# A change to a kernel

A Trainium2 kernel in raw Bass. Each change is traced through the code before it is run; then its result is given, and at the end why.

## The inputs

From the reference program:

~~~python
D_MODEL = 1024
BATCH = 1
SEQ = 256
DEPTH = 1
HEAD_DIM = 64
DSA_GROUPS = ((128, 1), (512, 4), (2048, 16))
DSA_HEADS_PER_GROUP = 4
DSA_HEADS = DSA_HEADS_PER_GROUP * len(DSA_GROUPS)
MOBA_HEADS = 8
MOBA_BLOCK = 256
MOBA_TOPK = 3
MOBA_Q_CHUNK = 64
D_FF = ((8 * D_MODEL // 3 + 127) // 128) * 128
DSA_WIDTH = DSA_HEADS * HEAD_DIM
MOBA_WIDTH = MOBA_HEADS * HEAD_DIM
DSA_OUT = DSA_HEADS_PER_GROUP * HEAD_DIM
IN_WIDTH = 3 * DSA_WIDTH + 3 * MOBA_WIDTH + 2 * D_MODEL
EPS = 1e-6
NEG = -1e30
f32 = jnp.float32
DEPTH_2 = 2
N_Q_A = 16
N_KV_A = 2
GROUP_A = N_Q_A // N_KV_A
WINDOW = 128
BLOCK = 128
N_H_B = 16
ROT_DIM = HEAD_DIM // 4
ROPE_THETA = 500000.0
D_FF_2 = -(-8 * D_MODEL // (3 * 256)) * 256
N_MIXERS = 2
N_A = (DEPTH_2 + 1) // 2
N_B = DEPTH_2 // 2
QKV_A = (N_Q_A + 2 * N_KV_A) * HEAD_DIM
QKV_B = 3 * N_H_B * HEAD_DIM
_drawn_inputs = setup_inputs
def setup_inputs(seed=0):
    out = dict(first_inputs(seed))
    for name, value in second_inputs(seed + 1).items():
        if name != "x":
            out[name + "_2"] = value
    return out
def setup_inputs(seed=0):
    import zlib
    import numpy as np
    out = dict(_drawn_inputs(seed))
    spreads = {}
    factors = {'norm_ffn1': 5.695,
     'norm_mix': 6.612,
     'norm_ffn2': 7.26,
     'norm_final': 2.768,
     'ada_b_2': 3.764,
     'norm1_g_2': 4.204,
     'q_norm_a_2': 8.0,
     'k_norm_a_2': 8.0,
     'sinks_a_2': 32.297,
     'norm2_g_2': 6.08}
    for name, (base, spread) in spreads.items():
        noise = np.random.default_rng([zlib.crc32(name.encode()), seed]).standard_normal(out[name].shape)
        drawn = base * np.exp(spread * noise) if base else spread * noise
        out[name] = __import__('jax').numpy.asarray(drawn.astype(out[name].dtype))
    for name, factor in factors.items():
        out[name] = (out[name] * factor).astype(out[name].dtype)
    return out
~~~

## The kernel

This version passes the check below. Parts that the changes do not touch are left out, as marked.

~~~python
from contextlib import ExitStack
import numpy as np
import concourse.bass as bass
from concourse import mybir
F32 = mybir.dt.float32
F32R = mybir.dt.float32r
I32 = mybir.dt.int32
ALU = mybir.AluOpType
ACT = mybir.ActivationFunctionType
AX = mybir.AxisListType
P = 128
T = 256
D = 1024
C = D // P
# ... lines 15 to 18 left out
RING = 5
EXTRA = 2
AHEAD = 4
UNIT = 2048
HALF = D // 2
# ... lines 24 to 34 left out
BASE, TOTAL = {}, 0
# ... lines 36 to 38 left out
def plan_slots():
# ... lines 40 to 44 left out
    slot, before, count = [], [], []
# ... lines 46 to 65 left out
SLOT, HELD, LOADS = plan_slots()
EXTRA_FIRST = min(u for u in range(BASE["ffn1"], TOTAL) if SLOT[u] >= RING)
H_BASE, _t = {}, 0
for _name, _n in [("norm0", 16), ("norm1", 16), ("y1", 6), ("merged", 8), ("norm2", 16), ("norm4", 16),
                  ("y2", 4), ("norm5", 16), ("norm6", 16), ("y3", 8), ("norm7", 16)]:
    H_BASE[_name] = _t
    _t += _n
X_STAGES = ["ffn0", "w_out", "ffn1", "wo_a", "ffn2", "wo_b", "ffn3"]
X_BASE = {name: 4 * i for i, name in enumerate(X_STAGES)}
# ... lines 75 to 77 left out
ROOT = {(_n, _t): i for i, (_n, _t) in enumerate(
# ... lines 79 to 141 left out
def program(nc, inp, out):
    with ExitStack() as ctx:
        def sb(name, shape, dt=F32):
            return ctx.enter_context(nc.sbuf_tensor(name, shape, dt))
        def sem(name):
            return ctx.enter_context(nc.semaphore(name))
        ring_at = (nc.sbuf_base + 31) // 32 * 32
        raw_main = sb("raw", [P, RING, UNIT])
        lo_main = nc.alloc_sbuf_tensor_at("w_lo", [P, RING, UNIT], F32R, offset=ring_at)
        hi_main = sb("w_hi", [P, RING, UNIT], F32R)
# ... lines 152 to 156 left out
        gate = sb("gate", [P, 2, D])
# ... lines 158 to 161 left out
        cond = sb("cond", [P, C])
# ... lines 163 to 189 left out
        xn = overlay("xn", 56 * T, [P, 2, D])
# ... lines 191 to 207 left out
        raw = [raw_main[:, i, :] for i in range(RING)] + [t[:, :] for t in raw_extra]
        w_lo = [lo_main[:, i, :] for i in range(RING)] + [t[:, :] for t in lo_extra]
        w_hi = [hi_main[:, i, :] for i in range(RING)] + [t[:, :] for t in hi_extra]
        ps = ctx.enter_context(nc.psum_tensor("ps", [P, 8, 512], F32))
# ... lines 212 to 219 left out
        def half(h):
            return slice(h * HALF, (h + 1) * HALF)
        w_loaded = [sem(f"w_loaded{i}") for i in range(RING + EXTRA)]
        first_loaded = [sem(f"first_loaded{i}") for i in range(4)]
        first_hi, first_lo = sem("first_hi"), sem("first_lo")
        ada_loaded = [sem(f"ada_loaded{i}") for i in range(ADA_SLOTS)]
        hi_ready, lo_ready, unit_done = sem("hi_ready"), sem("lo_ready"), sem("unit_done")
        ada_used = sem("ada_used")
        ident_in, const_in, dist_in, mask2_in = sem("ident_in"), sem("const_in"), sem("dist_in"), sem("mask2_in")
        x_loaded, vec_loaded = [sem(f"x_loaded{i}") for i in range(2)], sem("vec_loaded")
        cond_in, sinks_in, pos_in, final_in = sem("cond_in"), sem("sinks_in"), sem("pos_in"), sem("final_in")
        gate_in = [sem(f"gate_in{i}") for i in range(2)]
        cond_ready, zero_set = sem("cond_ready"), sem("zero_set")
        x_new, x_mul, x_final = sem("x_new"), sem("x_mul"), sem("x_final")
        sq_ready, std_ready, rstd_ready, xn_ready = sem("sq_ready"), sem("std_ready"), sem("rstd_ready"), sem("xn_ready")
# ... lines 235 to 241 stand in the diff
        gates_ready, merge_a, merge_b, merge_m = sem("gates_ready"), sem("merge_a"), sem("merge_b"), sem("merge_m")
        rope_v, rope_s, rope_a = sem("rope_v"), sem("rope_s"), sem("rope_a")
        stored = sem("stored")
        A = [{n: sem(f"at_{n}") for n in ("scores", "moved", "max", "nmax", "exp", "rcp", "probs", "turned", "copied",
                                          "pv", "out")}]
        G = {n: sem(f"gq_{n}") for n in ("unit0", "square", "sum", "log", "root", "gained", "spun", "tok", "keyed", "scaled",
                                         "values", "turn", "turned", "scores", "front", "below", "sink", "exp", "flip",
                                         "copied", "pv", "den", "rec", "y", "yturn", "ones")}
        S = {n: sem(f"st_{n}") for n in ("z", "zm", "abs", "e", "ln", "sp", "c", "ex", "a", "pv", "out")}
        block = ctx.enter_context(nc.Block())
        def wait(eng, s, n):
            if n > 0:
                eng.wait_ge(s, n)
        def ffn_gate(f, p):
            return BASE[f"ffn{f}"] + (0 if p == 0 else 3 * p - 1)
# ... lines 257 to 264 stand in the diff
            if f == 0 and (p, t) == (1, 0):
                return 3
            return p if f > 0 and p < 2 else t
        def hid_count(f, p, t):
            first = {(0, 0): 0, (1, 0): 1, (0, 1): 2, (1, 1): 3} if f > 0 else {}
# ... lines 270 to 285 left out
        def _(sp):
            def load(u):
# ... lines 288 to 292 left out
                if u == BASE["ffn2"] + 1:
                    sp.wait_ge(G["turn"], 6)
                    sp.wait_ge(G["sum"], 6)
                elif u == BASE["ffn2"] + 2:
                    sp.wait_ge(G["pv"], 16)
                elif u == EXTRA_FIRST:
                    sp.wait_ge(h_lo, H_BASE["merged"] + 8)
                elif u == BASE["ffn3"] + 1:
                    sp.wait_ge(S["pv"], 8)
                wait(sp, unit_done, HELD[u] + 1)
                sp.dma_start(raw[SLOT[u]], inp["w"][u]).then_inc(w_loaded[SLOT[u]], 16)
            sp.dma_start(const[:, 0:P], inp["const"][:, 0:P]).then_inc(ident_in, 16)
            sp.dma_start(vecs[:, :], inp["vecs"]).then_inc(vec_loaded, 16)
            load(0)
            sp.dma_start(x[:, 1, :], inp["x"].rearrange("(t p) d -> p t d", p=P)[:, 1, :]).then_inc(x_loaded[1], 16)
            for u in range(1, TOTAL):
                if u == BASE["ffn1"] + 8:
                    sp.wait_ge(h_lo, H_BASE["merged"])
                    sp.dma_start(final_g[:, :], inp["final_g"].partition_broadcast(P)).then_inc(final_in, 16)
                    sp.wait_ge(A[0]["moved"], 8)
                    sp.dma_start(const[:, C_DIST:C_DIST + 2 * SEG], inp["masks"]).then_inc(mask2_in, 16)
                if u == BASE["ffn2"] + 8:
                    sp.wait_ge(x_new, X_BASE["wo_a"] + 4)
                    sp.dma_start(gate[:, 0, :], inp["ada_b"][1][2 * D:3 * D].partition_broadcast(P)) \
                        .then_inc(gate_in[0], 16)
                if u == BASE["ffn3"]:
                    sp.wait_ge(x_new, X_BASE["ffn2"] + 4)
# ... lines 320 to 329 stand in the diff
            pool.wait_ge(w_loaded[4], 16)
            for n in range(ADA_UNITS):
                q, k = n // C, n % C
                w = inp[f"ada_w_{q // 6}"].rearrange("(p k) n -> p k n", p=P)
                wait(pool, ada_used, n - ADA_SLOTS + 1)
                pool.dma_start(ada_raw[:, n % ADA_SLOTS, :], w[:, k, (q % 6) * D:(q % 6 + 1) * D]) \
                    .then_inc(ada_loaded[n % ADA_SLOTS], 16)
        @block.scalar
        def _(act):
# ... lines 339 to 341 left out
            act.dma_start(cond[:, :], inp["c"].rearrange("(p k) -> p k", k=C)).then_inc(cond_in, 16)
            def late_inputs():
# ... lines 344 to 348 left out
                for i, q in enumerate(GATE):
                    act.dma_start(gate[:, i, :], inp["ada_b"][0][q * D:(q + 1) * D].partition_broadcast(P)) \
                        .then_inc(gate_in[i], 16)
            def hi(u):
                if u >= TOTAL:
                    return
                act.wait_ge(w_loaded[SLOT[u]], LOADS[u])
                act.activation(w_hi[SLOT[u]], raw[SLOT[u]], ACT.Copy).then_inc(hi_ready, 1)
            tables = []
# ... lines 358 to 364 stand in the diff
                    act.wait_ge(x_final, 2 * t + 2)
                else:
# ... lines 367 to 372 stand in the diff
            def norm_hi(n, t, h):
                for c in range(4 * h, 4 * h + 4):
                    if n in UNSHIFTED:
                        act.wait_ge(tx_done, TX_BASE[n] + 2 * t + h + 1)
                        src = ps[:, 4 + 2 * t + h, (c % 4) * P:(c % 4 + 1) * P]
                        act.activation(h_hi_t[:, c, tok(t)], src, ACT.Copy, scale=vec_t[:, 8 * n + c:8 * n + c + 1]) \
                            .then_inc(h_hi, 1)
                    else:
                        act.wait_ge(h_mod, HM_BASE[n] + C * t + c + 1)
                        act.activation(h_hi_t[:, c, tok(t)], xn[:, t, c * P:(c + 1) * P], ACT.Copy).then_inc(h_hi, 1)
            def ffn(f, n, then):
                late = f < 2
                def silu(p, t):
                    if t == 0:
                        act.wait_ge(gu0_done, f * PAIRS + p + 1)
                    else:
                        act.wait_ge(unit_done, ffn_gate(f, p) + 2)
                    if p == 0 and late:
                        act.wait_ge(rstd_ready, ROOT[2 * f, t] + 1)
                    if p > 0:
                        act.wait_ge(hid_done, hid_count(f, p - 1, t))
                    i = ROOT[2 * f, t] if late else 0
                    act.activation(silu_g[:, t, :], ps[:, gu_bank(f, p, t), 0:T], ACT.Silu,
                                   scale=rstd[:, i:i + 1] if late else 1.0).then_inc(silu_done, 1)
                def hid_hi_of(p, cols, count):
                    act.wait_ge(hidT_done, count)
                    act.activation(hid_hi[:, p % 2, cols], ps[:, 2, cols], ACT.Copy).then_inc(hidhi_done, 1)
                def pair(p):
                    ug, ud = ffn_gate(f, p), ffn_down(f, p - 1)
                    if p > 0:
                        hid_hi_of(p - 1, slice(0, 2 * T), hidT_count(f, p - 1) + 1)
                    hi(ug + AHEAD)
                    silu(p, 0)
                    silu(p, 1)
                    hi(ug + 1 + AHEAD)
                    if p > 0:
# ... lines 409 to 415 stand in the diff
                    silu(0, 0)
                    norm_hi(n, 1, 0)
                    norm_hi(n, 1, 1)
                    hi(u0 + AHEAD)
                    silu(1, 0)
                    hi(u0 + 1 + AHEAD)
                    silu(0, 1)
                    hi(u0 + 2 + AHEAD)
                    hid_hi_of(0, slice(0, 2 * T), hidT_count(f, 0) + 1)
                    silu(1, 1)
                    hi(u0 + 3 + AHEAD)
                    hi(u0 + 4 + AHEAD)
                for p in range(2, PAIRS - 1):
                    pair(p)
# ... lines 430 to 476 left out
            def split_hi(name, src, n, s, count):
                act.wait_ge(s, count)
                for c in range(n):
                    act.activation(h_hi_t[:, y_tile(n, c), :], src(c), ACT.Copy).then_inc(h_hi, 1)
            def copy_out(stage, j, bank, tile, function=ACT.Copy):
                u = BASE[stage] + j
                act.wait_ge(unit_done, u + 1)
# ... lines 484 to 487 left out
            def copy_wide(stage, t, g, tile):
                if t == 0:
                    act.wait_ge(value_done, 2 * (stage == "qkv_b") + g + 1)
                else:
                    act.wait_ge(unit_done, BASE[stage] + 2 * g + 2)
                act.activation(qkv[:, tile:tile + 4, tok(t)], ps[:, 2 * t + g, :].rearrange("p (e n) -> p e n", e=4),
                               ACT.Copy).then_inc(proj_out, 1)
            def copy_values(stage, j, bank, tile):
                u = BASE[stage] + j
                act.wait_ge(unit_done, u + 1)
# ... lines 498 to 501 left out
            def attention(k, jobs):
                a = A[k]
                def exps(j):
                    joint, segs, _ = jobs[j]
# ... lines 506 to 661 left out
            def gqa():
# ... lines 663 to 694 left out
                def copy_probs(i):
# ... lines 696 to 699 left out
                    act.activation(prob_a[:, i % 3, 0:n, :], ps[:, bank, 0:n * P].rearrange("p (m n) -> p m n", m=n),
                                   ACT.Copy).then_inc(G["copied"], 1)
# ... lines 702 to 714 left out
                def y_hi(k):
                    t, o = k // 2, k % 2
                    act.wait_ge(G["yturn"], k + 1)
                    act.activation(h_hi_t[:, 4 * o:4 * o + 4, tok(t)], ps[:, 0, :].rearrange("p (m n) -> p m n", m=4),
                                   ACT.Copy).then_inc(h_hi, 1)
# ... lines 720 to 784 left out
                norm_root(5, 0)
                copy_probs(15)
                y_hi(3)
                norm_hi(5, 0, 0)
                norm_hi(5, 0, 1)
                hi(v0 + 6)
                hi(v0 + 7)
                norm_root(5, 1)
                load_table(ACT.Silu)
# ... lines 794 to 816 stand in the diff
            copy_wide("w_in", 0, 0, 12)
            hi(BASE["w_in"] + 4)
            copy_wide("w_in", 0, 1, 26)
            copy_wide("w_in", 1, 0, 12)
            hi(BASE["w_in"] + 5)
# ... lines 822 to 825 left out
            for n in range(PASS, 23):
                u = BASE["w_in"] + n
                if n == 22:
                    act.wait_ge(unit_done, u + 1)
# ... lines 830 to 841 left out
            for c in range(C):
                act.wait_ge(merge_m, c // 2 + 1)
                act.activation(h_hi_t[:, c, :], qkv[:, 30 + c, :], ACT.Copy).then_inc(h_hi, 1)
# ... lines 845 to 852 left out
        def _(dve):
            V = nc.vector
            def lo(u):
                if u >= TOTAL:
                    return
                dve.wait_ge(hi_ready, u + 1)
                V.tensor_tensor(w_lo[SLOT[u]], raw[SLOT[u]], w_hi[SLOT[u]].bitcast(F32), ALU.subtract) \
                    .then_inc(lo_ready, 1)
            def ada(n):
# ... lines 862 to 869 left out
                else:
                    dve.wait_ge(ada_used, n)
                    V.scalar_tensor_tensor(acc, ada_raw[:, n % ADA_SLOTS, :], cond[:, k:k + 1], acc, ALU.mult,
                                           ALU.add).then_inc(ada_used, 1)
            def mod_job(q, h):
# ... lines 875 to 883 left out
                part = slice(8 * kind + 4 * h, 8 * kind + 4 * h + 4)
# ... lines 885 to 888 left out
                V.tensor_tensor(mod[:, layer, part], mod[:, layer, part], bias, ALU.add).then_inc(mod_bias, 1)
                if kind in SCALE and h == 1:
                    which = SCALE.index(kind)
                    dve.wait_ge(mod_bias, 8 * layer + 4 * which + 4)
                    V.scalar_tensor_tensor(mod_g[:, layer, which, :], mod[:, layer, 8 * kind:8 * kind + 8], 1.0,
                                           vec_t[:, 32 + 8 * layer + 16 * which:40 + 8 * layer + 16 * which], ALU.add,
                                           ALU.mult).then_inc(modg_done, 1)
            def add_to_x(stage, t, h, factor=None, gated=None):
                last_unit = BASE[stage] + dict(STAGES)[stage] - 1
                if t == 1 and h == 1:
                    dve.wait_ge(unit_done, last_unit + 1)
                else:
                    dve.wait_ge(acc_done, ACC_BASE[stage] + 2 * t + h + 1)
                dst, src = x[:, t, half(h)], ps[:, 4 + 2 * t + h, :]
                if gated is not None:
                    i, count = gated
                    V.tensor_tensor(xn[:, t, half(h)], src, gate[:, i, half(h)], ALU.mult).then_inc(x_mul, 1)
                    dve.wait_ge(x_mul, 4 * count + 2 * t + h + 1)
                    V.tensor_tensor(dst, dst, xn[:, t, half(h)], ALU.add).then_inc(x_new, 1)
                elif factor is not None:
# ... lines 909 to 914 stand in the diff
                V.reciprocal(rstd[:, i:i + 1], std[:, i:i + 1]).then_inc(rstd_ready, 1)
                if n in LATE:
                    return
                dve.wait_ge(rstd_ready, i + 1)
                for h in range(2):
                    if n == 3:
                        if t == 0 and h == 0:
                            dve.wait_ge(final_in, 16)
                        V.scalar_tensor_tensor(x[:, t, half(h)], x[:, t, half(h)], rstd[:, i:i + 1],
                                               final_g[:, half(h)], ALU.mult, ALU.mult).then_inc(x_final, 1)
                    else:
                        V.tensor_scalar(xn[:, t, half(h)], x[:, t, half(h)], rstd[:, i:i + 1], None, ALU.mult) \
# ... lines 927 to 931 left out
            def norm_mul(n, t, h):
                gain, shift = shifted[n]
                dve.wait_ge(tx_done, TX_BASE[n] + 2 * t + h + 1)
                for c in range(4 * h, 4 * h + 4):
                    V.tensor_scalar(xn[:, t, c * P:(c + 1) * P], turned_x(t, h, c), gain[:, c:c + 1], shift[:, c:c + 1],
                                    ALU.mult, ALU.add).then_inc(h_mod, 1)
            def norm_sub(n, t, h):
                for c in range(4 * h, 4 * h + 4):
                    dve.wait_ge(h_hi, h_count(n, t, c))
                    V.tensor_tensor(h_lo_t[:, c, tok(t)], xn[:, t, c * P:(c + 1) * P],
                                    h_hi_t[:, c, tok(t)].bitcast(F32), ALU.subtract).then_inc(h_lo, 1)
            def norm_lo(n, t, h):
                if n not in UNSHIFTED:
# ... lines 945 to 952 stand in the diff
            def ffn(f, n, then, factor=None, gated=None):
                late = f < 2
                def hidden(p, t):
                    i = ROOT[2 * f, t] if late else 0
                    if t == 0:
                        dve.wait_ge(gu0_done, f * PAIRS + p + 1)
                    else:
                        dve.wait_ge(unit_done, ffn_gate(f, p) + 2)
                    dve.wait_ge(silu_done, hid_count(f, p, t))
                    if p > 1:
                        dve.wait_ge(hidT_done, hidT_count(f, p - 2) + 1)
                    up = ps[:, gu_bank(f, p, t), T:2 * T]
                    if late:
                        V.scalar_tensor_tensor(hid[:, p % 2, t, :], up, rstd[:, i:i + 1], silu_g[:, t, :],
                                               ALU.mult, ALU.mult).then_inc(hid_done, 1)
                    else:
                        V.tensor_tensor(hid[:, p % 2, t, :], silu_g[:, t, :], up, ALU.mult).then_inc(hid_done, 1)
                def hid_lo_of(p, cols, count):
                    dve.wait_ge(hidhi_done, count)
                    V.tensor_tensor(hid_lo[:, p % 2, cols], ps[:, 2, cols], hid_hi[:, p % 2, cols].bitcast(F32),
                                    ALU.subtract).then_inc(hidlo_done, 1)
# ... lines 974 to 976 left out
                def pair(p):
                    ug, ud = ffn_gate(f, p), ffn_down(f, p - 1)
                    units = ada_of_pair(f * PAIRS + p)
                    if p > 0:
                        hid_lo_of(p - 1, slice(0, 2 * T), hidT_count(f, p - 1) + 1)
                    lo(ug + AHEAD)
                    hidden(p, 0)
                    hidden(p, 1)
                    for k in units[0:2]:
                        ada(k)
                    lo(ug + 1 + AHEAD)
                    for k in units[2:3]:
                        ada(k)
                    if p > 0:
                        lo(ud + AHEAD)
                    for k in units[3:4]:
                        ada(k)
# ... lines 994 to 1003 stand in the diff
                    norm_lo(n, 1, 0)
                    norm_lo(n, 1, 1)
                    lo(u0 + AHEAD)
                    hidden(1, 0)
                    lo(u0 + 1 + AHEAD)
                    hidden(0, 1)
                    lo(u0 + 2 + AHEAD)
                    hid_lo_of(0, slice(0, 2 * T), hidT_count(f, 0) + 1)
                    hidden(1, 1)
                    lo(u0 + 3 + AHEAD)
                    lo(u0 + 4 + AHEAD)
                for p in range(2, PAIRS - 1):
                    pair(p)
# ... lines 1017 to 1072 left out
            def split_lo(name, src, n, tiles=None):
                for c in range(n) if tiles is None else tiles:
                    dve.wait_ge(h_hi, H_BASE[name] + c + 1)
# ... lines 1076 to 1078 left out
            def attention(k, jobs):
                a = A[k]
                def front(j):
                    joint, segs, _ = jobs[j]
# ... lines 1083 to 1101 left out
                    V.tensor_scalar(stat[:, b, 4:8], stat[:, b, 0:4], -0.125, None, ALU.mult).then_inc(a["nmax"], 1)
                def back(j):
                    joint, segs, _ = jobs[j]
# ... lines 1105 to 1109 left out
                    if joint:
                        V.tensor_scalar(soft[:, b, 0:n, 0:P], soft[:, b, 0:n, 0:P], stat[:, b, 0:1], None, ALU.mult)
                        V.tensor_scalar(soft[:, b, 0:n, P:SEG], soft[:, b, 0:n, P:SEG], stat[:, b, 2:3], None,
                                        ALU.mult).then_inc(a["probs"], 1)
# ... lines 1114 to 1120 left out
            def merge():
                def gated(b, first, bank, s):
# ... lines 1123 to 1151 left out
            def angles():
# ... lines 1153 to 1159 left out
                count = [0]
# ... lines 1161 to 1177 left out
                half = 3.1415925
# ... lines 1179 to 1340 left out
            def stick():
# ... lines 1342 to 1349 left out
                def softplus(j):
                    dve.wait_ge(S["ln"], j + 1)
                    V.scalar_tensor_tensor(sp_buf[:, j % 2], z_bufs[j % 4][:, :, :], 0.0, sp_buf[:, j % 2],
                                           ALU.max, ALU.add).then_inc(S["sp"], 1)
                def exponent(j):
                    dve.wait_ge(S["c"], j + 1)
                    z = z_bufs[j % 4][:, :, :]
                    V.tensor_tensor(z, z, ps[:, 2:4, 0:SEG], ALU.subtract).then_inc(S["ex"], 1)
                def y_lo(j):
                    dve.wait_ge(h_hi, H_BASE["y3"] + j + 1)
# ... lines 1360 to 1407 left out
                add_to_x("wo_b", 0, 0, None, (0, 2))
                add_to_x("wo_b", 0, 1, None, (0, 2))
# ... lines 1410 to 1414 left out
                norm_sub(7, 0, 0)
                norm_sub(7, 0, 1)
                add_to_x("wo_b", 1, 0, None, (0, 2))
                add_to_x("wo_b", 1, 1, None, (0, 2))
                norm_rstd(7, 1)
# ... lines 1420 to 1442 stand in the diff
            dve.wait_ge(dist_in, 16)
            front, back = attention(0, attention_jobs_1())
            for n in range(23):
                t = n - DSA_FIRST
                if 1 <= t <= 8:
# ... lines 1448 to 1455 left out
            ffn(1, 2, 4, factor=0.5)
# ... lines 1457 to 1464 left out
        def _(pe):
# ... lines 1466 to 1471 left out
            def three_wide(dst, x_hi, x_lo, slot, cols, start, last):
                wh, wl = w_hi[slot][:, cols], w_lo[slot][:, cols]
                TE.matmul(dst, x_hi, wh, start=start, stop=False, skip_group_check=True)
                TE.matmul(dst, x_lo, wh, start=False, stop=False, skip_group_check=True)
                return TE.matmul(dst, x_hi, wl, start=False, stop=last, skip_group_check=True)
            def pair_unit(u, bank, parts=(0, 1)):
                for part in parts:
                    if part == 0:
                        pe.wait_ge(lo_ready, u + 1)
# ... lines 1481 to 1484 left out
                    if part == 1:
                        i.then_inc(unit_done, 1)
            def rows_unit(u, bank, x_hi, x_lo, first, last):
                pe.wait_ge(lo_ready, u + 1)
# ... lines 1489 to 1493 left out
                i.then_inc(unit_done, 1)
            def turn_x(n, t):
                if n == 0:
                    pe.wait_ge(x_loaded[t], 16)
                elif n in LATE:
                    pe.wait_ge(x_new, X_BASE[X_BEFORE_NORM[n]] + 2 * t + 2)
                src = x if n in LATE else xn
                for c in range(C):
                    if n not in LATE and c % 4 == 0:
                        pe.wait_ge(xn_ready, XN_BASE[n] + 2 * t + c // 4 + 1)
                    m = TE.transpose(ps[:, 4 + 2 * t + c // 4, (c % 4) * P:(c % 4 + 1) * P],
                                     src[:, t, c * P:(c + 1) * P], ident)
                    if c % 4 == 3:
                        m.then_inc(tx_done, 1)
# ... lines 1508 to 1514 left out
            def value_unit(u, t, bank):
                if t == 0:
                    pe.wait_ge(lo_ready, u + 1)
# ... lines 1518 to 1520 left out
                if t == 1:
                    i.then_inc(unit_done, 1)
            def value_pass(stage, n):
                for t in range(2):
                    for g in range(2):
                        for part in range(2):
                            u = BASE[stage] + 2 * g + part
                            if (t, g, part) == (0, 1, 0):
                                turn_x(n, 1)
                            if t == 0:
                                pe.wait_ge(lo_ready, u + 1)
                            for c in range(4 * part, 4 * part + 4):
                                if g == 0:
                                    pe.wait_ge(h_lo, h_count(n, t, c))
                                i = three_wide(ps[:, 2 * t + g, :], h_hi_t[:, c, tok(t)], h_lo_t[:, c, tok(t)], SLOT[u],
                                               slice((c % 4) * HALF, (c % 4 + 1) * HALF), c == 0, c == C - 1)
                            if t == 1:
                                i.then_inc(unit_done, 1)
                            elif part == 1:
# ... lines 1540 to 1557 stand in the diff
                        i.then_inc(unit_done, 1)
                    elif part == 1:
                        i.then_inc(gu0_done, 1)
                def turn_hid(p, tiles):
                    if p == PAIRS - 1 or p == 0:
# ... lines 1563 to 1569 left out
                def hi_of(p):
                    return lambda k, t: hid_hi[:, p % 2, t * T + k * P:t * T + (k + 1) * P]
                def lo_of(p):
                    return lambda k, t: hid_lo[:, p % 2, t * T + k * P:t * T + (k + 1) * P]
                def down(p, t, h, last=False):
                    return wide_rows([ffn_down(f, p)], t, h, hi_of(p), lo_of(p), [0], p == 0, last)
                def down_all(p):
                    pe.wait_ge(hidlo_done, hidT_count(f, p) + 1)
                    pe.wait_ge(lo_ready, ffn_down(f, p) + 1)
                    for t in range(2):
                        for h in range(2):
                            i = down(p, t, h)
                    i.then_inc(unit_done, 1)
                def mod_job(p):
# ... lines 1584 to 1586 left out
                    pe.wait_ge(ada_used, C * (q + 1))
                    wait(pe, mod_read, 2 * q + h)
                    if q % 6 in GATE:
                        TE.matmul(ps[:, 3, :], ones, ada_acc[:, q % 2, half(h)], start=True, stop=True) \
                            .then_inc(mod_ps, 1)
                        return
                    for k in range(4):
                        m = TE.transpose(ps[:, 3, k * P:(k + 1) * P],
# ... lines 1595 to 1601 stand in the diff
                    for t in range(2):
                        gate_up(1, 0, t)
                    turn_hid(0, (0, 1))
                    for t in range(2):
                        gate_up(1, 1, t)
                else:
                    gate_up(0, 0, 0)
                    gate_up(0, 1, 0)
                    turn_x(n, 1)
                    gate_up(1, 0, 0)
                    gate_up(1, 1, 0)
                    gate_up(0, 0, 1)
                    gate_up(0, 1, 1)
# ... lines 1615 to 1631 left out
                pe.wait_ge(lo_ready, ffn_down(f, p) + 1)
                down(p - 1, 0, 0)
                turn_hid(p, (0,))
                down(p - 1, 0, 1)
                pe.wait_ge(hidlo_done, hidT_count(f, p) + 1)
                for h in range(2):
                    down(p, 0, h, True).then_inc(acc_done, 1)
                gate_up(p, 0, 1)
                gate_up(p, 1, 1)
                if then is not None and then != 4:
                    turn_x(then, 0)
                down(p - 1, 1, 0)
                turn_hid(p, (1,))
                down(p - 1, 1, 1).then_inc(unit_done, 1)
                if then == 4:
# ... lines 1647 to 1653 stand in the diff
                l_of = lambda k, t: h_lo_t[:, k, tok(t)]
                def rows(t, j, h):
                    if h == 0:
                        pe.wait_ge(lo_ready, u0 + j + 1)
                        if name == "y2":
                            pe.wait_ge(h_lo, H_BASE[name] + 2 * t + j // 2 + 1)
                        else:
                            pe.wait_ge(h_lo, H_BASE[name] + 2 * j + 2)
                    i = wide_rows([u0 + j], t, h, h_of, l_of, [2 * j], j == 0, j == 3)
                    if j == 3 and (t, h) != (1, 1):
                        i.then_inc(acc_done, 1)
                    elif t == 1 and h == 1:
                        i.then_inc(unit_done, 1)
# ... lines 1667 to 1679 left out
            def attention(k, jobs):
# ... lines 1681 to 1699 left out
                def pv(j):
                    joint, segs, _ = jobs[j]
# ... lines 1702 to 1719 left out
            def gqa():
                u0 = BASE["qkv_a"]
                wo, _ = rows_parts("wo_a", "y2", 5)
                def unit(j, t, half):
                    u = u0 + j
                    if t == 0 and half == 0:
                        pe.wait_ge(lo_ready, u + 1)
                    if j == 0:
                        for c in range(4 * half, 4 * half + 4):
                            pe.wait_ge(h_lo, h_count(4, t, c))
# ... lines 1730 to 1737 left out
                    if half == 1:
                        i.then_inc(unit_done if t == 1 else G["unit0"], 1)
                def turn_qk(e):
                    t, o = PREPS[e]
                    wait(pe, G["turned"], e)
                    if e == 5:
                        pe.wait_ge(h_lo, H_BASE["y2"] + 1)
# ... lines 1745 to 1891 left out
            def stick():
# ... lines 1893 to 1902 left out
                def c(j):
                    pe.wait_ge(S["sp"], j + 1)
# ... lines 1905 to 1920 left out
                wo, _ = rows_parts("wo_b", "y3", 7)
# ... lines 1922 to 1970 left out
                    for h in range(2):
                        wo(1, j, h)
                turn_x(7, 0)
                for j in (2, 3):
                    for h in range(2):
# ... lines 1976 to 1984 stand in the diff
            step = attention(0, attention_jobs_1())
            for n in range(PASS, 23):
                before = max(m for m in range(n) if W_IN_BANKS[m] == W_IN_BANKS[n])
                pe.wait_ge(proj_out, before + 1)
                if n == 22:
# ... lines 1990 to 1997 left out
            for j in range(3):
                u = BASE["w_up"] + j
                first = (0, 2, 4)[j]
                pe.wait_ge(h_lo, H_BASE["y1"] + first + 2)
# ... lines 2002 to 2007 left out
                pe.wait_ge(lo_ready, u + 1)
                for b in range(4):
# ... lines 2010 to 2014 left out
                    i.then_inc(up_done if b < 3 else unit_done, 1)
# ... lines 2016 to 2021 left out
def kernel(**inputs):
# ... lines 2023 to 2033 left out
    def gate_up(gate, up, i):
        two = np.stack([arr(gate, i).reshape(2, 4, P, PAIRS, T), arr(up, i).reshape(2, 4, P, PAIRS, T)], 4)
        return two.transpose(3, 0, 2, 1, 4, 5).reshape(PAIRS, 2, P, UNIT)
    def ffn(gate, up, down, i):
# ... lines 2038 to 2071 left out
~~~

## The check

Each version is built for the chip and then run in the instruction-level simulator with its race detector on. The run must end, and the outputs must be finite and agree with the reference within bounds. A version can fail by a data race, a semaphore race, a deadlock, NaN or inf, wrong values, a read of memory that it has not written, or a refusal by the build. The simulator fills memory that was never written with NaN and refuses most reads of bytes that still belong to an earlier tile. The race detector takes semaphore waits and drains, with what follows from them, as order. Queue order serves between TensorE's matmuls and transposes, except in the row-tile case below; on another engine it does not order a compute instruction's write after an earlier compute instruction's read, whatever the distance. It also counts as data races, when nothing orders them, two engines on one PSUM bank and 32-partition quadrant, reads included; two matmuls from different row tiles of one tiling mode into one bank and quadrant; and two Pool instructions in which different Q7 cores both read or both write the same 16 partitions, the cores being counted from each operand's start partition. A wait on an engine's compute instruction covers its earlier compute instructions. Most reads of SBUF or PSUM bytes last written under another tensor's name are refused, padding included.

## Change 1, to the kernel above

~~~diff
--- before.py
+++ after.py
@@ -235,7 +235,7 @@
         tx_done, h_hi, h_lo, h_mod = sem("tx_done"), sem("h_hi"), sem("h_lo"), sem("h_mod")
         gu0_done, silu_done, hid_done = sem("gu0_done"), sem("silu_done"), sem("hid_done")
         hidT_done, hidhi_done, hidlo_done = sem("hidT_done"), sem("hidhi_done"), sem("hidlo_done")
-        acc_done = sem("acc_done")
+        acc_done, last_done = sem("acc_done"), sem("last_done")
         proj_out = sem("proj_out")
         mod_ps, mod_read, mod_bias, modg_done = sem("mod_ps"), sem("mod_read"), sem("mod_bias"), sem("modg_done")
         up_done, value_done = sem("up_done"), sem("value_done")
@@ -257,8 +257,7 @@
         def ffn_down(f, p):
             return BASE[f"ffn{f}"] + min(3 * p + 4, FFN_UNITS - 1)
         def h_count(n, t, c):
-            order = ((0, 0), (1, 0), (0, 1), (1, 1)) if n == 0 else ((0, 0), (0, 1), (1, 0), (1, 1))
-            return H_BASE[f"norm{n}"] + 4 * order.index((t, c // 4)) + c % 4 + 1
+            return H_BASE[f"norm{n}"] + C * t + c + 1
         def hidT_count(f, p):
             return (PAIRS + 1) * f + p
         def gu_bank(f, p, t):
@@ -320,10 +319,12 @@
                     sp.dma_start(gate[:, 1, :], inp["ada_b"][1][5 * D:6 * D].partition_broadcast(P)) \
                         .then_inc(gate_in[1], 16)
                 load(u)
-            for t in range(2):
-                sp.wait_ge(x_new, X_BASE["ffn3"] + 2 * t + 2)
-                sp.dma_start(out[t * P:(t + 1) * P, :], x[:, t, :]).then_inc(stored, 16)
-            sp.wait_ge(stored, 32)
+            sp.wait_ge(x_new, X_BASE["ffn3"] + 2)
+            sp.dma_start(out[0:P, :], x[:, 0, :]).then_inc(stored, 16)
+            for n, cols in ((3, half(0)), (4, slice(HALF, HALF + T)), (5, slice(HALF + T, D))):
+                sp.wait_ge(x_new, X_BASE["ffn3"] + n)
+                sp.dma_start(out[P:T, cols], x[:, 1, cols]).then_inc(stored, 16)
+            sp.wait_ge(stored, 64)
         @block.gpsimd
         def _(pool):
             pool.memset(table[:, 0:1], 0.0).then_inc(zero_set, 1)
@@ -358,7 +359,7 @@
             def load_table(function):
                 tables.append(function)
                 act.activation(table[:, len(tables):len(tables) + 1], table[:, 0:1], function)
-            def norm_root(n, t):
+            def norm_square(n, t):
                 if n == 0:
                     act.wait_ge(x_loaded[t], 16)
                 elif n == 4:
@@ -367,6 +368,10 @@
                     act.wait_ge(x_new, X_BASE[X_BEFORE_NORM[n]] + 2 * t + 2)
                 i = ROOT[n, t]
                 act.activation(junk[:, :], x[:, t, :], ACT.Square, accum_out=ssq[:, i:i + 1]).then_inc(sq_ready, 1)
+            def norm_root(n, t, squared=False):
+                if not squared:
+                    norm_square(n, t)
+                i = ROOT[n, t]
                 act.wait_ge(sq_ready, i + 1)
                 act.activation(std[:, i:i + 1], ssq[:, i:i + 1], ACT.Sqrt, bias=eps, scale=1.0 / D) \
                     .then_inc(std_ready, 1)
@@ -409,7 +414,13 @@
                         hi(ud + AHEAD)
                 u0 = BASE[f"ffn{f}"]
                 if f == 0:
-                    pair(0)
+                    silu(0, 0)
+                    silu(0, 1)
+                    hi(3)
+                    act.wait_ge(cond_in, 16)
+                    act.activation(cond[:, :], cond[:, :], ACT.Silu).then_inc(cond_ready, 1)
+                    hi(4)
+                    hi(5)
                     pair(1)
                     late_inputs()
                 else:
@@ -794,23 +805,25 @@
             act.wait_ge(zero_set, 1)
             load_table(ACT.Sqrt)
             act.wait_ge(vec_loaded, 16)
+            norm_square(0, 0)
             norm_hi(0, 0, 0)
             for c in range(4):
                 act.wait_ge(first_loaded[c], 16)
                 act.activation(w_hi[0][:, c * 512:(c + 1) * 512], raw[0][:, c * 512:(c + 1) * 512], ACT.Copy) \
                     .then_inc(first_hi if c < 3 else hi_ready, 1)
+            norm_hi(0, 0, 1)
             norm_hi(0, 1, 0)
-            norm_hi(0, 0, 1)
-            hi(1)
+            act.wait_ge(w_loaded[SLOT[1]], LOADS[1])
+            for c in range(4):
+                act.activation(w_hi[1][:, c * 512:(c + 1) * 512], raw[1][:, c * 512:(c + 1) * 512], ACT.Copy) \
+                    .then_inc(first_hi if c < 3 else hi_ready, 1)
             norm_hi(0, 1, 1)
             hi(2)
+            norm_square(0, 1)
             act.wait_ge(const_in, 16)
-            norm_root(0, 0)
-            norm_root(0, 1)
+            norm_root(0, 0, True)
+            norm_root(0, 1, True)
             load_table(ACT.Silu)
-            hi(3)
-            act.wait_ge(cond_in, 16)
-            act.activation(cond[:, :], cond[:, :], ACT.Silu).then_inc(cond_ready, 1)
             ffn(0, 0, 1)
             norm_hi(1, 1, 0)
             norm_hi(1, 1, 1)
@@ -909,6 +922,17 @@
                     V.scalar_tensor_tensor(dst, src, factor, dst, ALU.mult, ALU.add).then_inc(x_new, 1)
                 else:
                     V.tensor_tensor(dst, dst, src, ALU.add).then_inc(x_new, 1)
+            def add_last(i, count):
+                for q in range(2):
+                    if q == 0:
+                        dve.wait_ge(last_done, 1)
+                    else:
+                        dve.wait_ge(unit_done, TOTAL)
+                    cols = slice(HALF + q * T, HALF + (q + 1) * T)
+                    V.tensor_tensor(xn[:, 1, cols], ps[:, 7, q * T:(q + 1) * T], gate[:, i, cols], ALU.mult) \
+                        .then_inc(x_mul, 1)
+                    dve.wait_ge(x_mul, 4 * count + 4 + q)
+                    V.tensor_tensor(x[:, 1, cols], x[:, 1, cols], xn[:, 1, cols], ALU.add).then_inc(x_new, 1)
             def norm_rstd(n, t):
                 i = ROOT[n, t]
                 dve.wait_ge(std_ready, i + 1)
@@ -945,8 +969,9 @@
                     norm_mul(n, t, h)
                     norm_sub(n, t, h)
                     return
-                dve.wait_ge(h_hi, h_count(n, t, 4 * h + 3))
                 for c in range(4 * h, 4 * h + 4):
+                    if n == 0 or c == 4 * h:
+                        dve.wait_ge(h_hi, h_count(n, t, c if n == 0 else 4 * h + 3))
                     V.scalar_tensor_tensor(h_lo_t[:, c, tok(t)], turned_x(t, h, c), vec_t[:, 8 * n + c:8 * n + c + 1],
                                            h_hi_t[:, c, tok(t)].bitcast(F32), ALU.mult, ALU.subtract) \
                         .then_inc(h_lo, 1)
@@ -994,10 +1019,18 @@
                     modulation(p)
                 def add(t):
                     for h in range(2):
-                        add_to_x(f"ffn{f}", t, h, factor, gated)
+                        if f == 3 and t == 1 and h == 1:
+                            add_last(*gated)
+                        else:
+                            add_to_x(f"ffn{f}", t, h, factor, gated)
                 u0 = BASE[f"ffn{f}"]
                 if f == 0:
-                    pair(0)
+                    hidden(0, 0)
+                    hidden(0, 1)
+                    lo(3)
+                    dve.wait_ge(cond_ready, 1)
+                    lo(4)
+                    lo(5)
                     pair(1)
                 else:
                     hidden(0, 0)
@@ -1420,23 +1453,23 @@
                 lo(v0 + 7)
             dve.wait_ge(vec_loaded, 16)
             norm_lo(0, 0, 0)
-            for c in range(4):
-                if c < 3:
-                    dve.wait_ge(first_hi, c + 1)
-                else:
-                    dve.wait_ge(hi_ready, 1)
-                cols = slice(c * 512, (c + 1) * 512)
-                V.tensor_tensor(w_lo[0][:, cols], raw[0][:, cols], w_hi[0][:, cols].bitcast(F32), ALU.subtract) \
-                    .then_inc(first_lo if c < 3 else lo_ready, 1)
+            def first_units(u):
+                for c in range(4):
+                    if c < 3:
+                        dve.wait_ge(first_hi, 3 * u + c + 1)
+                    else:
+                        dve.wait_ge(hi_ready, u + 1)
+                    cols = slice(c * 512, (c + 1) * 512)
+                    V.tensor_tensor(w_lo[u][:, cols], raw[u][:, cols], w_hi[u][:, cols].bitcast(F32), ALU.subtract) \
+                        .then_inc(first_lo if c < 3 else lo_ready, 1)
+            first_units(0)
+            norm_lo(0, 0, 1)
             norm_lo(0, 1, 0)
-            norm_lo(0, 0, 1)
-            lo(1)
+            first_units(1)
             norm_lo(0, 1, 1)
             lo(2)
             norm_rstd(0, 0)
             norm_rstd(0, 1)
-            lo(3)
-            dve.wait_ge(cond_ready, 1)
             ffn(0, 0, 1, factor=0.5)
             norm_lo(1, 1, 0)
             norm_lo(1, 1, 1)
@@ -1540,18 +1573,18 @@
                                 i.then_inc(value_done, 1)
             def ffn(f, n, then):
                 u0 = BASE[f"ffn{f}"]
-                def gate_up(p, part, t):
+                def gate_up(p, part, t, chunks=(0, 1, 2, 3)):
                     u = ffn_gate(f, p) + part
-                    if t == 0 and u > 0:
+                    if t == 0 and u > 1:
                         pe.wait_ge(lo_ready, u + 1)
                     before = bank_before(f, p, t)
                     if part == 0 and before is not None:
                         pe.wait_ge(hid_done, hid_count(f, *before))
-                    for c in range(4 * part, 4 * part + 4):
+                    for c in (4 * part + k for k in chunks):
                         if p == 0:
                             pe.wait_ge(h_lo, h_count(n, t, c))
-                        if u == 0 and t == 0:
-                            pe.wait_ge(*((first_lo, c + 1) if c < 3 else (lo_ready, 1)))
+                        if u < 2 and t == 0:
+                            pe.wait_ge(*((first_lo, 3 * u + c % 4 + 1) if c % 4 < 3 else (lo_ready, u + 1)))
                         i = three_wide(ps[:, gu_bank(f, p, t), :], h_hi_t[:, c, tok(t)], h_lo_t[:, c, tok(t)], SLOT[u],
                                        slice((c % 4) * 512, (c % 4 + 1) * 512), c == 0, c == C - 1)
                     if t == 1:
@@ -1595,7 +1628,9 @@
                                          ada_acc[:, q % 2, h * HALF + k * P:h * HALF + (k + 1) * P], ident)
                     m.then_inc(mod_ps, 1)
                 if f == 0:
-                    gate_up(0, 0, 0)
+                    gate_up(0, 0, 0, (0, 1, 2))
+                    turn_x(0, 1)
+                    gate_up(0, 0, 0, (3,))
                     gate_up(0, 0, 1)
                     gate_up(0, 1, 0)
                     gate_up(0, 1, 1)
@@ -1647,7 +1682,15 @@
                     turn_x(then, 0)
                 pe.wait_ge(hidlo_done, hidT_count(f, p) + 2)
                 down(p, 1, 0, True).then_inc(acc_done, 1)
-                down(p, 1, 1, True).then_inc(unit_done, 1)
+                if f < 3:
+                    down(p, 1, 1, True).then_inc(unit_done, 1)
+                    return
+                for q in range(2):
+                    for k in range(2):
+                        i = three_wide(ps[:, 7, q * T:(q + 1) * T], hi_of(p)(k, 1), lo_of(p)(k, 1),
+                                       SLOT[ffn_down(f, p)], slice(k * D + HALF + q * T, k * D + HALF + (q + 1) * T),
+                                       False, k == 1)
+                    i.then_inc(last_done if q == 0 else unit_done, 1)
             def rows_parts(stage, name, then):
                 u0 = BASE[stage]
                 h_of = lambda k, t: h_hi_t[:, k, tok(t)]
@@ -1976,9 +2019,8 @@
                         wo(1, j, h)
             pe.wait_ge(ident_in, 16)
             turn_x(0, 0)
-            for _ in range(10):
+            for _ in range(6):
                 TE.matmul(ps[:, 0, 0:P], ident, ident, start=True, stop=True)
-            turn_x(0, 1)
             ffn(0, 0, 1)
             pe.wait_ge(const_in, 16)
             value_pass("w_in", 1)
~~~

### Trace

1. Hunks, in order.
   - A new semaphore `last_done`.
   - `h_count` loses its special order for norm 0: now `H_BASE + C*t + c + 1` for every norm.
   - SP: the output goes out in four DMAs at x_new +2, +3, +4, +5, with `stored` at 64.
   - ACT: `norm_square` is split from `norm_root`.
   - ACT `ffn(0)`: `pair(0)` is written out as silu, silu, hi(3), cond Silu, hi(4), hi(5).
   - ACT head: reordered, and unit 1 is split in four chunks through `first_hi`.
   - DVE `add_last`: the last half of x in two quarters from PSUM bank 7.
   - DVE `norm_lo`: for n == 0, a wait per c in place of one wait for the fourth.
   - DVE `ffn`: `add` calls `add_last`, and `pair(0)` is written out.
   - DVE head: `first_units(0)` and `first_units(1)`.
   - PE `gate_up`: a chunk list and chunk waits for unit 1.
   - PE `ffn(0)`: `turn_x(0, 1)` sits between chunks 2 and 3.
   - PE tail: bank 7 in two column halves, with `last_done` and `unit_done`.
   - PE head: 6 warm-up matmuls instead of 10, and `turn_x(0, 1)` moved out.

2. Does the new `h_count` match the issue order? ACT runs norm_hi(0,0,0), (0,0,1), (0,1,0), (0,1,1), each adding 4 to `h_hi`. For n = 0, t = 0, c = 0 gives 1; t = 0, c = 4 gives 5; t = 1, c = 0 gives 9; t = 1, c = 7 gives 16. DVE issues norm_lo in the same order for `h_lo`. `H_BASE["norm0"]` is 0 with 16 entries, so the counts fit.

3. Can the start deadlock?
   - PE: turn_x(0,0) raises `tx_done` to 2, then chunks 0 to 2 of unit 0 wait for `h_lo` 1, 2, 3 and `first_lo` 1, 2, 3.
   - ACT: norm_square(0,0) needs x_loaded, norm_hi(0,0,0) needs `tx_done` 1, then `first_hi` reaches 3 and `hi_ready` 1.
   - DVE: norm_lo(0,0,0), then first_units(0) gives `first_lo` 3 and `lo_ready` 1.
   - PE then runs turn_x(0,1) after `x_loaded[1]`, which SP issues behind load(0). `tx_done` goes to 4, which frees norm_hi(0,1,0).
   - norm_hi(0,0,1) needed only `tx_done` 2. Nothing waits in a circle.

4. Unit 1. ACT raises `first_hi` to 4, 5, 6, then `hi_ready` to 2. DVE waits `3*1 + c + 1` = 4, 5, 6, then `hi_ready` 2, and raises `first_lo` to 6 and `lo_ready` to 2. PE waits `first_lo` 4, 5, 6 (`3*u + c%4 + 1`), then `lo_ready` 2. The counts agree, and unit 2 still uses hi(2)/lo(2).

5. Does turn_x(0,1) in the middle of the accumulation disturb it? It writes banks 6 and 7 (`4 + 2*t + c//4`); the gate accumulation stands in `gu_bank(0, 0, 0)`, whose body is left out. The warm-up matmuls on bank 0 precede it on the same queue. The zero region stays within a bank, so a different bank is untouched. The printed lines do not show a clash.

6. `norm_lo` for n == 0. Which engines read which bank? ACT, c = 0..3: `src = ps[:, 4 + 2*t + h, (c%4)*P : ...]`, so for t = 0, h = 0 all four activations read bank 4, waiting only for `tx_done` 1. DVE reads `turned_x(t, h, c)`; its body is left out, but `norm_mul` waits for `tx_done` before it, and h_lo is the same product minus h_hi, so it is the transposed x in the same bank 4. That norm 0 takes this branch follows from the first head line `norm_hi(0, 0, 0)` standing ahead of any rstd and from the new `if n == 0` written there.
   - Before: `dve.wait_ge(h_hi, h_count(n, t, 4*h + 3))` is `h_hi` 4, so all four ACT reads of bank 4 are done before the first DVE read.
   - Now: for c = 0 DVE waits `h_hi` 1. ACT's c = 1, 2, 3 reads of bank 4 have no wait on DVE at all.

7. Does anything order DVE's c = 0 read against ACT's c = 1 read? ACT's c = 1 waits for `tx_done` only, already met. DVE's first read waits for ACT c = 0. No semaphore links DVE c = 0 with ACT c = 1 either way. Both take 128 partitions, hence every quadrant of bank 4. Disjoint columns do not help: the Trainium skill's PSUM page says ScalarE and VectorE on one bank and quadrant at once raise `PSUM_COLLISION`, reads against reads included. The check counts the pair as a data race. The same happens on banks 5, 6 and 7 for the other three calls. This is a finding.

8. `add_last` against the PE tail. PE: q = 0 writes `ps[:, 7, 0:256]` and its last matmul increments `last_done`; q = 1 follows at once, writing `ps[:, 7, 256:512]`, with no wait between. DVE: q = 0 waits `last_done` 1, then reads `ps[:, 7, 0:256]`. Is the q = 1 matmul ordered with that read? PE does not wait for DVE, and DVE waits for `unit_done` TOTAL only before its own q = 1. So DVE reads bank 7 while TensorE may write bank 7, same quadrants. A second race of the same kind. Disjoint columns of one bank again do not separate them.

9. Values of the tail. Weight columns `k*D + HALF + q*T` cover the second half of each 1024 block in two pieces, `start` False, stop on k = 1, so the sums add to bank 7 as before. `x_mul` waits 4*count + 4 and + 5 follow three earlier increments. `x_new` reaches +5; SP's four DMAs sum to 64 in `stored`. These agree.

10. `norm_square` and `norm_root(…, True)`: `sq_ready` is raised in the order t = 0, 1, and the waits ask i + 1. In the middle `Copy` activations run, with no set change in the printed lines.

11. Removed `pair(0)` on DVE also drops `ada_of_pair(0)` and `modulation(0)`. Their bodies are left out, so whether pair 0 had any unit is not visible; if it had, `ada(n)` would wait for ever. The cond order is kept: DVE waits `cond_ready` 1 before pair(1).

12. Weighing. The first fault met is in the first tile: DVE reads bank 4 after one ACT copy, while three more ACT reads of that bank are unordered with it, on every schedule. The bank 7 overlap at the end is a second of the same class. The possible hang of step 11 rests on unseen lines and lies later. The forecast is a data race through a PSUM bank conflict.

Verdict before the run: it fails with a data race (chance of passing: 4 in 100).

### Result

The version failed with a data race.

~~~text
PsumBankConflict: PSUM bank conflict (core 0): DVE READ(ps) and the earlier Activation READ(ps) both use PSUM bank 4, partitions 0-31, and nothing orders them: the earlier instruction is Activation instruction #9 and engine DVE is only synchronized with Activation instructions through #6.
Prior Instruction I-696 : ACT Activation wait:S[tx_done]>=1 out=[dt.float32r@h_hi_t_set+768:[[2048, 128], [1, 128]]] in=[dt.float32@ps_set+2432:[[4096, 128], [1, 128]], 0, dt.float32@vecs_set+3:[[160, 128], [1, 1]], 0] func=ActivationFunctionType.Copy  update:S[h_hi]++1
Current Instruction I-2207 : DVE TensorScalarPtr wait:S[h_hi]>=1 out=[dt.float32r@h_lo_t_set:[[2048, 128], [1, 128]]] in=[dt.float32@ps_set+2048:[[4096, 128], [1, 128]], dt.float32@vecs_set:[[160, 128], [1, 1]], dt.float32@h_hi_t_set:[[2048, 128], [1, 128]]] op0=AluOpType.mult reverse0=False op1=AluOpType.subtract reverse1=False apply_transpose=False is_tensor_scalar_addr=False is_scalar_tensor_tensor=True is_tensor_tensor_scan=False negate_second_output=False  update:S[h_lo]++1
~~~

## Trying a fix

Steps 6 and 7 found it: DVE's wait `h_hi` >= 1 covers Activation #6 (c = 0), while #9 is c = 3, at `ps_set+2432`, also bank 4. The four-copy wait returns. Step 8's bank 7 overlap is mended too: PE waits for `x_new` before q = 1.

~~~diff
--- before.py
+++ after.py
@@ -970,7 +970,6 @@
                     norm_sub(n, t, h)
                     return
+                dve.wait_ge(h_hi, h_count(n, t, 4 * h + 3))
                 for c in range(4 * h, 4 * h + 4):
-                    if n == 0 or c == 4 * h:
-                        dve.wait_ge(h_hi, h_count(n, t, c if n == 0 else 4 * h + 3))
                     V.scalar_tensor_tensor(h_lo_t[:, c, tok(t)], turned_x(t, h, c), vec_t[:, 8 * n + c:8 * n + c + 1],
                                            h_hi_t[:, c, tok(t)].bitcast(F32), ALU.mult, ALU.subtract) \
@@ -1687,4 +1686,6 @@
                     return
                 for q in range(2):
+                    if q == 1:
+                        pe.wait_ge(x_new, X_BASE["ffn3"] + 4)
                     for k in range(2):
                         i = three_wide(ps[:, 7, q * T:(q + 1) * T], hi_of(p)(k, 1), lo_of(p)(k, 1),
~~~

All four ACT reads of a bank now precede DVE's first. At the tail, `x_new` reaches +4 after three earlier adds and the q = 0 add, which needs only `last_done`; PE raises that before it waits, so no circle is visible. The wait also covers DVE's read of bank 7. The left-out `ada_of_pair` remains the chief risk: step 11's dropped units could hang. A pass is likely. Chance of passing: 82 in 100.

The patched version passed the check.

The patch cures the bank 4 fault and, at the same slip's second place, adds the bank 7 order. No run tested that tail edit alone, and the patched version was not run on a chip. It gives up the per-c ACT/DVE overlap and the q = 1 matmuls' overlap with the q = 0 update. The forecast's "needs only `last_done`" is false: the add also waits for `x_mul`, which DVE's own multiply raises.

## Why change 1 failed

Two engines must use one PSUM bank and quadrant in turn, reads included, whichever columns they take; the check's text names the bank and the quadrant, not the columns. Before the change, the wait for the fourth `h_hi` of the half gave that turn. On a chip, the Trainium skill's PSUM page reports that overlapping ScalarE and VectorE reads raise `PSUM_COLLISION`, mostly with wrong data for the readers. This kernel was not run there.

The trace in hindsight. One remark is false: step 5 says that the body of `gu_bank` is left out, but it is printed (`return p if f > 0 and p < 2 else t`). Its conclusion holds: `gu_bank(0, 0, 0)` is bank 0, and `turn_x(0, 1)` writes banks 6 and 7.

Steps 6 and 7 decided it. Step 6's branch for norm 0 and the source of `turned_x` rested on left-out lines, and the operands in the message confirm both.

Step 8's second race follows from the printed lines, but no run showed it, since the first fault ended the run and the patched version mends both. A wait on `x_mul` would have covered DVE's read of the bank; the one on `x_new` also takes in the add.

Step 11's possible hang did not occur: the patched version keeps the written-out `pair(0)` and passed.

To carry over. When a wait is made finer so that a second engine may start on part of a PSUM bank, check whether the first engine still has unordered accesses, reads included, to the same bank and quadrant. Disjoint columns do not separate them.
